# A change to a kernel

A Trainium2 kernel in raw Bass. Each change is traced through the code before it is run; then its result is given, and at the end why.

## The inputs

From the reference program:

~~~python
D_MODEL = 1024
BATCH = 1
SEQ = 256
DEPTH = 2
GRID_W = 64
CTX_LEN = 256
N_MIXERS = 4
EPS = 1e-6
ROPE_THETA = 10000.0
Q_BLOCK = 128
FNET_GROUPS = 8
FNET_GROUP_DIM = D_MODEL // FNET_GROUPS
DIFF_HEAD_DIM = 64
DIFF_HEADS = D_MODEL // (2 * DIFF_HEAD_DIM)
HGRN_EXPAND = 128
HGRN_HEADS = D_MODEL // HGRN_EXPAND
HGRN_HEAD_V = D_MODEL // HGRN_HEADS
HGRN_FORGET_DIM = HGRN_HEADS * HGRN_EXPAND
HGRN_CHUNK = 64
GQA_HEAD_DIM = 128
GQA_Q_HEADS = D_MODEL // GQA_HEAD_DIM
GQA_KV_HEADS = 2
GQA_GROUP = GQA_Q_HEADS // GQA_KV_HEADS
D_FF = -(-8 * D_MODEL // (3 * 256)) * 256
N_FNET_LAYERS = len(range(0, DEPTH, N_MIXERS))
N_DIFF_LAYERS = len(range(1, DEPTH, N_MIXERS))
N_HGRN_LAYERS = len(range(2, DEPTH, N_MIXERS))
N_GQA_LAYERS = len(range(3, DEPTH, N_MIXERS))
DEPTH_2 = 1
N_META = 16
MLA_HEADS = 8
MLA_NOPE = 128
MLA_ROPE = 64
MLA_V = 128
MLA_Q_RANK = 256
MLA_KV_RANK = 256
MLA_WIDTH = MLA_HEADS * MLA_V
ROPE_BASE = 10000.0
NA_HEADS = 16
NA_HEAD_DIM = 64
def setup_inputs(seed=0):
    out = dict(first_inputs(seed))
    for name, value in second_inputs(seed + 1).items():
        if name != "x":
            out[name + "_2"] = value
    return out
def setup_inputs(seed=0):
    import zlib
    import numpy as np
    out = dict(_drawn_inputs(seed))
    spreads = {}
    factors = {'fnet_b_out': 7.473,
     'diff_q_gain': 8.0,
     'diff_k_gain': 8.0,
     'diff_lambda': 2.975,
     'diff_subln_gain': 5.308,
     'norm_w_2': 5.962,
     'q_lat_norm_w_2': 8.0,
     'kv_lat_norm_w_2': 8.0,
     'mla_qn_w_2': 8.0,
     'mla_qpe_w_2': 8.0,
     'mla_kn_w_2': 8.0,
     'mla_kpe_w_2': 8.0,
     'na_q_norm_w_2': 8.0,
     'na_k_norm_w_2': 8.0,
     'na_meta_bias_2': 3.872}
    for name, (base, spread) in spreads.items():
        noise = np.random.default_rng([zlib.crc32(name.encode()), seed]).standard_normal(out[name].shape)
        drawn = base * np.exp(spread * noise) if base else spread * noise
        out[name] = jnp.asarray(drawn.astype(out[name].dtype))
    for name, factor in factors.items():
        out[name] = (out[name] * factor).astype(out[name].dtype)
    return out
~~~

## The kernel

This version passes the check below. Parts that the changes do not touch are left out, as marked.

~~~python
import math
from contextlib import ExitStack
import numpy as np
import concourse.bass as bass
from concourse import mybir
F32 = mybir.dt.float32
F32R = mybir.dt.float32r
ACT = mybir.ActivationFunctionType
ALU = mybir.AluOpType
AX_X = mybir.AxisListType.X
P = 128
D = 1024
KD = D // P
L = 256
# ... lines 15 to 24 left out
N_META = 16
L2 = L + N_META
MLA_HEADS, MLA_NOPE, MLA_ROPE, MLA_V, MLA_RANK = 8, 128, 64, 128, 256
NA_HEADS, NA_DIM, NA_WIN_R, NA_WIN_C = 16, 64, 8, 16
# ... lines 29 to 35 left out
IN_QLAT, IN_KVLAT, IN_KPE, IN_GMLA = 0, 256, 512, 576
# ... lines 37 to 45 left out
KEYS_W = 2 * NEAR + 2 * N_META
def shape_tables():
# ... lines 48 to 54 left out
    norm = 1.0 / math.sqrt(L * P)
# ... lines 56 to 85 left out
KEPT = sum(list(TABLE_COLS.values())[:N_KEPT])
# ... lines 87 to 94 left out
N_PAR = sum(PAR_ROWS.values())
N_ADA = 2 * 6 * KD
# ... lines 97 to 103 stand in the diff
        out[name] = at
        at += n
    out["end"] = at
    return out
G = slab_starts()
# ... lines 109 to 122 left out
    _group.update(first=len(ADA_SLABS), pairs_before=sum(x["n"] for x in ADA_GROUPS[:_g]))
    for _i, _slot in enumerate(_group["slots"]):
        ADA_SLABS.append(dict(group=_g, p=_i // 2, half=_i % 2, slot=_slot,
                              use=sum(x["slot"] == _slot for x in ADA_SLABS)))
# ... lines 127 to 132 left out
def build(nc, d, out):
    with ExitStack() as ctx:
        def sb(name, shape, dt=F32):
            return ctx.enter_context(nc.sbuf_tensor(name, shape, dt))
        def sem(name):
            return ctx.enter_context(nc.semaphore(name))
        ps = ctx.enter_context(nc.psum_tensor("ps", [P, 8, 512], F32))
        x_lat = sb("x_lat", [P, KD, L])
        x_ctx = sb("x_ctx", [P, KD, LC])
        x_meta = sb("x_meta", [P, KD, N_META])
        HW = L2 + L
        hh = sb("hh", [P, KD, HW], F32R)
        hl = sb("hl", [P, KD, HW], F32R)
        ah = sb("ah", [P, 2, HW], F32R)
        al = sb("al", [P, 2, HW], F32R)
        raw = sb("raw", [P, RAW_SLOTS, SLAB])
# ... lines 149 to 151 left out
        tab = sb("tab", [P, KEPT])
        ex = sb("ex", [P, 2, 2, 512])
        sq = sb("sq", [P, 2, HW])
        rstd = sb("rstd", [P, 2, HW])
        nrm = sb("nrm", [P, 2, HW])
        t1 = sb("t1", [P, L2])
        rows = big[:, 12000:12000 + 2 * P]
# ... lines 159 to 172 left out
        eps_c = sb("eps_c", [P, 1])
# ... lines 174 to 182 left out
        T, at = {}, 0
# ... lines 184 to 221 left out
        kn = view(4096, 8 * L2, "p (h n) -> p h n", h=8)
        kp = view(6272, L2)
# ... lines 224 to 229 stand in the diff
        ng = view(4352, 2048, "p (h n) -> p h n", h=8)
        runs = view(RUNS_AT, NA_HEADS * RUN, "p (h n) -> p h n", h=NA_HEADS)
        bias = view(6400 + 8 * KEYS_W, 4 * KEYS_W, "p (s n) -> p s n", s=4)
# ... lines 233 to 256 left out
        def par_of(name, k=0, n=1):
            at = N_ADA + PAR_AT[name] + k
            return par[:, at:at + n]
# ... lines 260 to 275 left out
        rounded = sem("half_rounded")
        split = sem("half_split")
# ... lines 278 to 295 left out
        s_added = sem("norm_squares_added")
        s_rstd = sem("norm_rstd")
# ... lines 298 to 303 stand in the diff
        s_f1s = sem("fnet_inner_scaled")
        s_f2 = sem("fnet_outer")
# ... lines 306 to 308 left out
        s_x = sem("x_updated")
# ... lines 310 to 314 left out
        s_unit = sem("unit_done")
        s_usq = sem("unit_squared")
        s_usum = sem("unit_summed")
        s_urs = sem("unit_rstd")
        s_unrm = sem("unit_normed")
        s_ucp = sem("unit_copied")
# ... lines 321 to 352 left out
        def positive(eng, s, value):
            if type(value) is int and value <= 0:
                return
            eng.wait_ge(s, value)
# ... lines 357 to 395 left out
        def load_slab(sp, g, at, src, k, n):
# ... lines 397 to 400 left out
            sp.dma_start(raw[:, at % RAW_SLOTS, 0:k * n].rearrange("p (k n) -> p k n", k=k),
                         src.rearrange("(k p) n -> p k n", p=P)).then_inc(landed[at % RAW_SLOTS], 16)
# ... lines 403 to 408 left out
        def round_next(act, q, n=1):
            for h in range(q, q + n):
                if h + AHEAD < 2 * G["end"]:
                    round_half(act, h + AHEAD, h + AHEAD)
        def split_next(dve, q, n=1):
            for h in range(q, q + n):
                if h + AHEAD < 2 * G["end"]:
                    split_low(dve, h + AHEAD, h + AHEAD)
        def mod_parts(layer, n, ctx_too):
# ... lines 418 to 420 left out
            if ctx_too:
                parts.append((lambda k: x_ctx[:, k, :], L, LC, lambda k: gsc[:, layer, n, k, 1:2],
                              lambda k: ada[:, layer, sec * KD + k, 1:2]))
# ... lines 424 to 429 stand in the diff
            "ffn1": (KD, D, mod_parts(1, 1, False), hh, hl),
            "second": (KD, D, [(lambda k: x_lat[:, k, :], 0, L, lambda k: par_of("norm_w", k), None),
# ... lines 432 to 437 left out
        BASE, SPLIT_BASE, at = {}, {}, 0
        at_s = 0
        for name, (tiles, *_rest) in NORMS.items():
            BASE[name], SPLIT_BASE[name] = at, at_s
            at += tiles
# ... lines 443 to 449 stand in the diff
        def added_before(name, k):
            return GATHERED.index(name) * (N_ADDED - 1) + max(k, 0)
        def norm_square(act, name, k):
            _, _, parts, _, _ = NORMS[name]
            b = BASE[name]
            if name in X_OF:
                act.wait_ge(s_x, X_OF[name] + k + 1)
            if name in GATHERED and k >= 2:
                act.wait_ge(s_added, added_before(name, max(k - 2, 1)))
            elif k >= 2:
                act.wait_ge(s_sum, b + k - 1)
            at = 0
            for src, _, w, _, _ in parts:
                ins = nc.scalar.activation(sq[:, k % 2, at:at + w], src(k), ACT.Square)
                at += w
            ins.then_inc(s_sq, 1)
        def norm_rstd(act, link, name):
            tiles, dim, parts, _, _ = NORMS[name]
            n = sum(p[2] for p in parts)
            act.wait_ge(s_sum, BASE[name] + tiles)
            for bank, a, b in SUMS[name]:
                ins = nc.scalar.activation(rstd[:, 1, a:b], ps[:, bank, 0:b - a], ACT.Ln, bias=eps_c[:, 0:1],
                                           scale=1.0 / dim)
            link(ins)
# ... lines 474 to 482 stand in the diff
                    ins = nc.scalar.activation(hi[:, k, off:off + w], norm_place(src, k, at, w), ACT.Identity,
                                               bias=shift(k) if shift else 0.0)
                    at += w
                ins.then_inc(s_hh, 1)
        def norm_act(act, link, name):
            for k in range(NORMS[name][0]):
                norm_square(act, name, k)
# ... lines 490 to 496 stand in the diff
            positive(dve, s_h, b)
            def scaled(k):
                if k >= 2:
                    dve.wait_ge(s_h, b + k - 1)
                at = 0
                for src, _, w, scale, _ in parts:
                    ins = nc.vector.scalar_tensor_tensor(out=norm_place(src, k, at, w), in0=src(k),
                                                         scalar=scale(k), in1=rstd[:, 0, at:at + w],
                                                         op0=ALU.mult, op1=ALU.mult)
                    at += w
                ins.then_inc(s_mul, 1)
            def shifted(k):
                dve.wait_ge(s_mul, b + k + 1)
                if hi is not None:
                    dve.wait_ge(s_hh, sb_ + k + 1)
                at = 0
                for part, off, w, _, shift in parts:
                    src = norm_place(part, k, at, w)
                    if hi is None:
                        ins = nc.vector.tensor_scalar(h32[:, k, off:off + w], src, shift(k), None, ALU.add)
                    else:
                        ins = nc.vector.scalar_tensor_tensor(
                            out=lo[:, k, off:off + w], in0=src, scalar=shift(k) if shift else 0.0,
                            in1=hi[:, k, off:off + w].bitcast(F32), op0=ALU.add, op1=ALU.subtract)
                    at += w
# ... lines 522 to 527 stand in the diff
        def squares_added(pool, name):
            n = sum(p[2] for p in NORMS[name][2])
            for k in range(1, N_ADDED):
                pool.wait_ge(s_sq, BASE[name] + k + 1)
# ... lines 532 to 536 left out
                nc.gpsimd.tensor_tensor(sq_acc[:, 0:n], first, sq[:, k % 2, 0:n], ALU.add).then_inc(s_added, 1)
        def norm_sum(pe, name, k):
            tiles, _, parts, _, _ = NORMS[name]
            if name in GATHERED and k < N_ADDED:
                if k == N_ADDED - 1:
                    pe.wait_ge(s_added, added_before(name, k))
                    bank, a, b = SUMS[name][0]
                    nc.tensor.matmul(ps[:, bank, 0:b - a], T["ones"], sq_acc[:, a:b], start=True, stop=False)\
                        .then_inc(s_sum, N_ADDED)
                return
            pe.wait_ge(s_sq, BASE[name] + k + 1)
            for bank, a, b in SUMS[name]:
                ins = nc.tensor.matmul(ps[:, bank, 0:b - a], T["ones"], sq[:, k % 2, a:b], start=(k == 0),
                                       stop=(k == tiles - 1))
            ins.then_inc(s_sum, 1)
# ... lines 552 to 554 left out
        def unit(kind, q, k, col, cols, width, frees, **kw):
            return dict(kind=kind, q=q, k=k, col=col, cols=cols, w=width, frees=frees, **kw)
        def seg(dst, a, b):
            return (dst, a, b)
        DIFF_UNITS, LAT_UNITS, GATE_UNITS, MLA_UNITS, NA_GATE_UNITS, NA_UNITS = [], [], [], [], [], []
        for h in range(8):
            DIFF_UNITS.append(unit("head", 2 * G["diff_k"] + h, KD, 0, P, NT, 1,
                                   red="half", dim=64, gain="dk", rope=("cos_d", "sin_d", L),
                                   out=[seg(dk[:, h, L:NT], L, NT)], dst=dk[:, h, 0:L]))
        for s in range(4):
            for h in (2 * s, 2 * s + 1):
                DIFF_UNITS.append(unit("head", 2 * DQ_G[s] + h % 2, KD, 0, P, L, 1,
                                       red="half", dim=64, gain="dq", rope=("cos_d", "sin_d", L), out=[],
                                       dst=dq[:, h, :]))
# ... lines 569 to 583 stand in the diff
            return [unit("head", q, 2, j * MLA_NOPE, P, L, 0, red="ones", dim=128, gain="qn", rope=None,
                         out=[seg(qn[:, 2 * f + j, :], 0, L)], src=0) for j in range(2)] + \
                   [unit("head", q, 2, 2 * MLA_NOPE, P, L, 1, red="half", dim=64, gain="qpe",
                         rope=("cos_m", "sin_m", L), out=[], dst=qp[:, f, :], src=0)]
        def key_value_units(h2):
            q = 2 * UKV_G[h2 // 2] + h2 % 2
            keys = [unit("head", q, 2, j * 256, P, L2, 0, red="ones", dim=128, gain="kn", rope=None,
                         out=[seg(kn[:, 2 * h2 + j, :], 0, L2)] if j == 0 else
                         [seg(kn[:, 2 * h2 + j, 0:N_META], L, L2), seg(kn[:, 2 * h2 + j, N_META:L2], 0, L)],
                         src=L) for j in range(2)]
            values = [unit("token", q, 2, None, 256, P if t < 2 else N_META, int(t == 2), tok=L + t * P, src=L,
                           dst=mv[:, t, h2 * 256:(h2 + 1) * 256] if t < 2 else
# ... lines 596 to 602 left out
        for s in range(4):
            second, third = na_v[s][1:]
# ... lines 605 to 616 left out
        for m in range(8):
            NA_UNITS.append(unit("head", 2 * G["naq"] + m, KD, 0, P, L, 1, red="half",
                                 dim=64, gain="naq", rope=None, out=[seg(nq[:, m, :], 0, L)]))
        for m in range(8):
            NA_UNITS.append(unit("head", 2 * G["nak"] + m, KD, 0, P, L2, 1, red="half",
                                 dim=64, gain="nak", rope=None,
                                 out=[seg(nkx[:, m, NEAR:NEAR + N_META], L, L2), seg(nkx[:, m, 0:NEAR], 0, NEAR),
                                      seg(nkx[:, m, NEAR + 2 * N_META:], L - NEAR, L)]))
        for u, bank in zip(na_v[3], (6, 5, 6)):
            NA_UNITS.append(dict(u, bank=bank))
        for m in range(8):
# ... lines 628 to 634 stand in the diff
                n_unit += 1
                n_mid += not u["frees"]
                u["mid"] = n_mid
                if u["kind"] == "head":
                    u["h"] = n_head
                    n_head += 1
                    if u["rope"]:
                        u["r"] = n_rope
                        n_rope += 1
# ... lines 644 to 649 stand in the diff
        ALL_UNITS = [u for phase in PHASES for u in phase]
        META_UNITS = [u for u in ALL_UNITS if u["kind"] == "meta"]
        last_in = {}
        for phase in PHASES:
# ... lines 654 to 660 left out
        def unit_out(u):
            bank = u["bank"]
            if u["kind"] == "token":
                return ps[0:u["w"], bank, 0:u["cols"]]
            return ps[0:u["cols"], bank, 0:u["w"]]
        def unit_done(eng, u):
            if u["frees"]:
                eng.wait_ge(used, u["q"] + 1)
            else:
                eng.wait_ge(s_unit, u["mid"])
        def unit_start(pe, u, first_of_half):
            if first_of_half:
                pe.wait_ge(split, u["q"] + 1)
            v = u["prev"]
            if v:
                if v["kind"] == "head":
# ... lines 677 to 686 stand in the diff
            o = unit_out(u) if u["kind"] != "meta" else None
            if u["kind"] == "meta":
                ins = nc.tensor.matmul(ps[32 * (k % 4):32 * (k % 4) + N_META, u["bank"], 0:256], x_meta[:, k, :],
                                       raw[:, q // 2 % RAW_SLOTS, k * 256:(k + 1) * 256], start=(k < 4), stop=(k >= 4))
            elif u["kind"] == "token":
                tok = slice(u["tok"], u["tok"] + u["w"])
                if u["col"] is None:
                    def cols(w):
                        return tile_of(w, q, 2, 512)[:, k, :].rearrange("p (h two e) -> p h two e", h=2,
                                                                        two=2)[:, :, 1, :]
                else:
                    def cols(w):
                        at = (q - 1) % SPLIT_SLOTS
                        return w[:, at:at + 2, k * P:(k + 1) * P]
                oo = o.rearrange("p (h e) -> p h e", h=2)
                nc.tensor.matmul(oo, mh[:, k, tok], cols(wh), start=first, stop=False)
                nc.tensor.matmul(oo, mh[:, k, tok], cols(wl), start=False, stop=False)
                ins = nc.tensor.matmul(oo, ml[:, k, tok], cols(wh), start=False, stop=last)
            elif q == 2 * G["kpe"] + 1:
                at = q - 1 + k // 4
                m = slice(off, off + u["w"])
                ins = product(o, tile_of(wh, at, 4, P)[:, k % 4, :], tile_of(wl, at, 4, P)[:, k % 4, :],
                              mh[:, k, m], ml[:, k, m], first, last)
            else:
                n = P if u["k"] == KD else (384 if q // 2 in UQ_G else 512)
                whv, wlv = tile_of(wh, q, u["k"], n), tile_of(wl, q, u["k"], n)
                c = slice(u["col"], u["col"] + u["cols"])
                m = slice(off, off + u["w"])
                ins = product(o, whv[:, k, c], wlv[:, k, c], mh[:, k, m], ml[:, k, m], first, last)
            if last:
                if u["frees"]:
# ... lines 718 to 723 stand in the diff
                if i == 0 and h_base is not None:
                    for u in phase[:2]:
                        unit_start(pe, u, True)
                    for k in range(KD):
                        pe.wait_ge(s_h, h_base + k + 1)
                        for u in phase[:2]:
                            unit_tile(u, k)
                elif before <= i < len(phase) and (i > 1 or h_base is None):
                    unit_start(pe, phase[i], i == 0 or phase[i - 1]["q"] != phase[i]["q"])
# ... lines 733 to 744 stand in the diff
                halves.append(phase[i - 1]["q"])
            if i < len(phase) and phase[i]["frees"]:
                halves.append(phase[i]["q"] + 1 - phase[i]["frees"])
            return halves
        def units_act(act, link, phase, halves=True):
            lag = phase[0]["lag"]
# ... lines 751 to 762 stand in the diff
                                ins = nc.scalar.activation(place, unit_out(u)[:, c * P:(c + 1) * P], f)
                        else:
# ... lines 765 to 778 stand in the diff
            unit_done(dve, u)
            part = [ps[32 * j:32 * j + N_META, u["bank"], 0:256] for j in range(4)]
            so_far = [x_ctx_flat[32 * j:32 * j + N_META, 5 * L:6 * L] for j in range(4)]
            positive(dve, s_meta, u["v"])
            link(nc.vector.tensor_copy(so_far[1], part[0]))
            for j in (1, 2):
                link(nc.vector.tensor_tensor(so_far[j + 1], part[j], so_far[j], ALU.add))
            nc.vector.tensor_tensor(u["dst"], part[3], so_far[3], ALU.add).then_inc(s_meta, 1)
        def units_dve(dve, link, mark, phase):
            lag = phase[0]["lag"]
            for i in range(len(phase) + lag):
                if i >= lag and phase[i - lag]["kind"] == "head":
                    u = phase[i - lag]
                    m = u["cols"]
                    o = unit_out(u)
                    dve.wait_ge(s_urs, u["h"] + 1)
                    outs = list(u["out"])
                    if u["rope"]:
                        w = u["rope"][2]
                        old = [v for v in ROPED if v["h"] == u["h"] - 2]
                        if old:
                            dve.wait_ge(s_urdy, old[0]["r"] + 1)
# ... lines 801 to 807 stand in the diff
                    u = phase[i - lag]
                    m = u["cols"]
                    cos, sin, w = u["rope"]
                    dve.wait_ge(s_unrm, u["h"] + 1)
# ... lines 812 to 819 left out
                    for r, n, place in places:
                        ins = nc.vector.tensor_tensor(place, t1[r, n], turned[r, n], ALU.add)
                    ins.then_inc(s_urdy, 1)
                if i < len(phase) and phase[i]["kind"] == "meta":
                    meta_summed(dve, link, phase[i])
                for q in halves_after(phase, i):
                    split_next(dve, q)
            done = [u for u in phase if u.get("rope")]
            if done:
                dve.wait_ge(s_urdy, done[-1]["r"] + 1)
        def chunk_plan(keys):
# ... lines 831 to 856 left out
        def att_pe(pe, a, tail, last_unit):
            for i in range(a["steps"] + 6):
# ... lines 859 to 870 left out
                if i % 2 == 1 and 0 <= (i - 5) // 2 < a["heads"]:
# ... lines 872 to 874 left out
                    if h == 0:
                        pe.wait_ge(s_ucp, 16)
# ... lines 877 to 887 left out
                if 2 <= i < a["steps"] + 2:
                    j0 = i - 2
                    pe.wait_ge(s_w, a["s0"] + j0 + 1)
                    if j0 == 1:
                        pe.wait_ge(s_ucp, 16)
# ... lines 893 to 1274 left out
        def outproj_pe(pe, halves, n, base, norm, first_wait, between=None, before=()):
# ... lines 1276 to 1294 left out
        X_FNET, X_FFN0, X_DIFF, X_FFN1 = 0, 8, 16, 24
        X_OF = {"ffn0": X_FNET, "diff": X_FFN0, "ffn1": X_DIFF, "second": X_FFN1}
# ... lines 1297 to 1300 left out
        def _(sp):
            def load(g, src, k, n):
                load_slab(sp, g, g, src, k, n)
            sp.dma_start(rows[0:N_PAR, P:2 * P], d["params"]).then_inc(s_rows, 16)
            sp.dma_start(tab[:, 0:FIRST], d["tables"][:, 0:FIRST]).then_inc(s_rows, 16)
            sp.dma_start(rows[0:N_ADA, 0:P], d["b_ada"]).then_inc(s_rows, 16)
# ... lines 1307 to 1372 left out
            with sp.Fori(0, 5) as i:
                for t in range(2):
# ... lines 1375 to 1383 stand in the diff
                load(NAV_G[s], w_in[0, :, IN_NAV + s * 256:IN_NAV + (s + 1) * 256], KD, 256)
            for s in range(4):
# ... lines 1386 to 1408 left out
        def _(pool):
# ... lines 1410 to 1413 left out
            def late_both(i, layer, col):
                for j in range(4):
                    if type(i) is int and i == 0:
                        pool.wait_ge(s_x, X_FNET + KD)
# ... lines 1418 to 1432 left out
            pool.dma_start(tab[:, FIRST:], d["tables"][:, FIRST:]).then_inc(s_tab, 16)
# ... lines 1434 to 1449 left out
            pool.wait_ge(s_ucp, na_v[2][1]["c"] + 1)
# ... lines 1451 to 1455 left out
            nc.gpsimd.memset(bias[:, :, NEAR + N_META:NEAR + 2 * N_META], MASKED).then_inc(s_gap, 1)
# ... lines 1457 to 1483 left out
        def _(act):
            def link(ins):
                a_count[0] += 1
                ins.then_inc(a_ch, 1)
                act.wait_ge(a_ch, a_count[0])
# ... lines 1489 to 1509 left out
            for part in range(2):
                c = slice(part * 512, (part + 1) * 512)
                for a in range(2):
                    nc.scalar.activation(half_sum[a][:, c], xin[:, 2 * a + 1, c], ACT.Copy,
                                         scale=tok_rstd[:, 2 * a + 1:2 * a + 2]).then_inc(s_second, 1)
# ... lines 1515 to 1522 left out
            for g in range(KD):
# ... lines 1524 to 1529 left out
                nc.scalar.activation(m[:, :, 0:P + 1:P],
                                     ps[:, b, 0:2 * P + 2].rearrange("p (s n) -> p s n", s=2)[:, :, 0:P + 1:P],
                                     ACT.Copy).then_inc(s_f2q, 1)
# ... lines 1533 to 1536 left out
                nc.scalar.activation(by_column(hh[:, g, 0:NT]), by_row(mixed[:, g % 2, :]), ACT.Copy).then_inc(s_f2a, 1)
            for m, q in enumerate(FNET_OUT_Q):
                act.wait_ge(used, q + 1)
                if m >= 2:
                    act.wait_ge(s_x, m - 1)
                nc.scalar.activation(ex[:, m % 2, 0, :], ps[:, m % 4, :], ACT.Identity, scale=1.0,
                                     bias=par_of("fnet_b", m)).then_inc(s_opa, 1)
# ... lines 1544 to 1554 left out
            def act_round(layer, k, at, n, q0):
                if type(k) is not int or k >= 2:
# ... lines 1557 to 1562 stand in the diff
                for k in range(2):
                    act_round(layer, k + 2, k, n, q0)
# ... lines 1565 to 1570 left out
                act_round(layer, 20, 20, n, q0)
                nc.scalar.activation(hh[:, 0, 0:n], big[:, 21 * n:22 * n], ACT.Copy).then_inc(s_ar, 1)
# ... lines 1573 to 1583 stand in the diff
            def first_rounds(layer, n, q0):
                act.wait_ge(s_act, layer * KF + 2)
# ... lines 1586 to 1623 left out
                for t in range(2):
                    ffn1_turn(2 * i + 1 + t, q1 + 4 + 4 * t)
# ... lines 1626 to 1634 stand in the diff
                ins = nc.scalar.activation(x_tok[:, 0, c * 512:(c + 1) * 512], ps[:, 4 + c, :], ACT.Copy)
            ins.then_inc(s_xta, 1)
# ... lines 1637 to 1646 left out
        def _(dve):
            def link(ins):
                v_count[0] += 1
                ins.then_inc(v_ch, 1)
                dve.wait_ge(v_ch, v_count[0])
            def mark(ins):
# ... lines 1653 to 1709 left out
            for k in range(KD):
                dve.wait_ge(s_turn, 3 + k)
                nc.vector.tensor_copy(by_column(x_lat[:, k, :]), by_row(ps[:, k % 2, 0:L])).then_inc(s_turn_v, 1)
# ... lines 1713 to 1734 left out
            def inner_scaled(g):
# ... lines 1736 to 1743 left out
                nc.vector.scalar_tensor_tensor(out=first, in0=ada[:, 0, g:g + 2, :], scalar=math.sqrt(L / P),
                                               in1=first, op0=ALU.mult, op1=ALU.add).then_inc(s_f1s, 2)
# ... lines 1746 to 1756 left out
            def outer_low(g):
                dve.wait_ge(s_f2a, g + 1)
                dve.wait_ge(s_f2d, g + 1)
                nc.vector.tensor_tensor(by_column(hl[:, g, 0:NT]), by_row(mixed[:, g % 2, :]),
                                        by_column(hh[:, g, 0:NT].bitcast(F32)), ALU.subtract).then_inc(s_f2v, 1)
# ... lines 1762 to 1804 left out
            for m, q in enumerate(FNET_OUT_Q):
                dve.wait_ge(s_opa, m + 1)
                add_gated(ex[:, m % 2, 0, :], 0, 2, m, L, 0, x_lat, 0)
                add_gated(ex[:, m % 2, 0, :], 0, 2, m, LC, L, x_ctx, 1).then_inc(s_x, 1)
# ... lines 1809 to 1815 left out
            def up_times_gate(i, j, n, tile, q):
                dve.wait_ge(used, q + 1)
                dve.wait_ge(s_silu, tile + 2 * i + j + 1)
                nc.vector.tensor_tensor(big[:, bass.ds(i * (2 * n) + j * n, n)], nrm[:, j, 0:n],
                                        ps[:, 2 + j, 0:n], ALU.mult).then_inc(s_act, 1)
            def act_split(layer, k, at, n, q0):
# ... lines 1822 to 1827 stand in the diff
                    late_out()
                    dve.wait_ge(s_adav, 24)
# ... lines 1830 to 1840 left out
                nc.vector.tensor_tensor(hl[:, 0, 0:n], big[:, 21 * n:22 * n], hh[:, 0, 0:n].bitcast(F32),
                                        ALU.subtract).then_inc(s_as, 1)
                for k in range(18, 20):
                    split_next(dve, q0 + k)
                for m in range(KD):
                    if m < KD - 1:
                        dve.wait_ge(s_fin, layer * (KD - 1) + m + 1)
                    else:
                        dve.wait_ge(used, q0 + KF)
                    ins = add_gated(ps[:, m, :], layer, 5, m, L, 0, x_lat, 0)
# ... lines 1851 to 1860 stand in the diff
                if j == 0 and not odd:
                    positive(dve, s_asum, batch)
# ... lines 1863 to 1911 left out
            for m in range(KD):
                q = 2 * G["diff_out"] + m
                dve.wait_ge(used, q + 1)
                add_gated(ps[:, m % 4, :], 1, 2, m, L, 0, x_lat, 0).then_inc(s_x, 1)
                split_next(dve, q)
            dve.wait_ge(s_x, X_DIFF + KD)
# ... lines 1918 to 1930 left out
                for t in range(2):
                    ffn1_turn(2 * i + 1 + t, q1 + 4 + 4 * t)
# ... lines 1933 to 1946 stand in the diff
            units_dve(dve, link, mark, NA_GATE_UNITS)
            units_dve(dve, link, mark, NA_UNITS[:-1])
# ... lines 1949 to 1961 left out
        def _(pe):
            def stay_awake(n, bank, operand, width):
                for _ in range(n):
                    nc.tensor.matmul(ps[:, bank, 0:width], operand[:, 0:P], operand[:, 0:width], start=True, stop=True)
# ... lines 1966 to 1969 left out
            nc.tensor.transpose(ps[:, 0, N_ADA:N_ADA + N_PAR], rows[0:N_PAR, P:2 * P],
                                T["ident"][0:N_PAR, 0:N_PAR]).then_inc(s_turn, 1)
# ... lines 1972 to 2096 left out
            for m in range(4, KD):
                q = FNET_OUT_Q[m]
                pe.wait_ge(split, q + 1)
                pe.wait_ge(s_x, X_FNET + m - 3)
# ... lines 2101 to 2129 left out
            def half_ffn(q, at, n, bank, h_base=None, between=None):
                order = [(m, k) for m in range(2) for k in range(KD)] if h_base is None else \
                    [(m, k) for k in range(KD) for m in range(2)]
                for m, k in order:
# ... lines 2134 to 2137 left out
                    if h_base is not None and m == 0:
                        pe.wait_ge(s_h, h_base + k + 1)
# ... lines 2140 to 2159 left out
            def ffn_out(layer, g0, n, norm, awake):
                q0 = 2 * g0
# ... lines 2162 to 2169 left out
                pe.wait_ge(split, q0 + KF)
                pe.wait_ge(s_as, (layer + 1) * KF)
                for m in range(KD):
# ... lines 2173 to 2179 left out
                        ins.then_inc(s_fin, 1)
                    else:
# ... lines 2182 to 2192 stand in the diff
                positive(pe, s_silu, i * 2)
                half_ffn(first, at, NT, 0, h_base, between)
# ... lines 2195 to 2210 left out
            pe.wait_ge(s_x, X_FFN0 + KD)
# ... lines 2212 to 2214 left out
            pe.wait_ge(s_ucp, 14)
# ... lines 2216 to 2234 left out
            ffn1_turn(0, q1, BASE["ffn1"])
            with pe.Fori(0, 5) as i:
# ... lines 2237 to 2254 stand in the diff
            units_pe(pe, MLA_UNITS)
            pe.wait_ge(s_urdy, ROPED[-1]["r"] + 1)
            pe.wait_ge(s_unrm, max(u["h"] for u in MLA_UNITS if u["kind"] == "head") + 1)
            pe.wait_ge(s_ucp, max(u["c"] for u in MLA_UNITS if "c" in u) + 1)
# ... lines 2259 to 2269 left out
            pe.wait_ge(s_unrm, max(u["h"] for u in NA_UNITS if u["kind"] == "head") + 1)
            pe.wait_ge(s_ucp, NA_GATE_UNITS[-1]["c"] + 1)
# ... lines 2272 to 2333 left out
~~~

## The check

Each version is built for the chip and then run in the instruction-level simulator with its race detector on. The run must end, and the outputs must be finite and agree with the reference within bounds. A version can fail by a data race, a semaphore race, a deadlock, NaN or inf, wrong values, a read of memory that it has not written, or a refusal by the build. The simulator fills memory that was never written with NaN and refuses most reads of bytes that still belong to an earlier tile.

## Change 1, to the kernel above

~~~diff
--- before.py
+++ after.py
@@ -97,7 +97,7 @@
 def slab_starts():
     stages = [("fnet_out", 4), ("ffn0_in", 22), ("ffn0_out", 11),
               ("diff_k", 4), ("diff_qv", 8), ("diff_out", 4), ("ffn1_in", 22), ("ffn1_out", 11),
-              ("kpe", 1), ("lat", 2), ("gmla", 4), ("mix", 7),
+              ("lat", 2), ("kpe", 1), ("gmla", 4), ("mix", 7),
               ("gna", 4), ("naq", 4), ("nak", 4), ("nav3", 1), ("out2", 8)]
     at, out = 0, {}
     for name, n in stages:
@@ -224,6 +224,7 @@
         mv = view(6544, 3072, "p (t e) -> p t e", t=3)
         mg = view(9616, 2048, "p (h n) -> p h n", h=8)
         lat32 = ex[:].rearrange("p a b c -> p (a b c)")[:, 0:2 * HW].rearrange("p (k n) -> p k n", k=2)
+        kpe_inverse = ex[:].rearrange("p a b c -> p (a b c)")[:, 2 * HW + L2:2 * HW + 2 * L2]
         kpe_turned = ex[:].rearrange("p a b c -> p (a b c)")[:, 2 * HW:2 * HW + L2]
         nq = view(0, 2048, "p (h n) -> p h n", h=8)
         nkx = view(6400, 8 * KEYS_W, "p (h n) -> p h n", h=8)
@@ -298,6 +299,9 @@
         s_mul = sem("norm_scaled")
         s_hh = sem("norm_rounded")
         s_h = sem("norm_out")
+        s_early = sem("unnormed_rows_rounded")
+        s_rows2 = sem("unnormed_rows_split")
+        s_latq = sem("query_latent_scaled")
         s_f1 = sem("fnet_inner")
         s_f1a = sem("fnet_inner_out_act")
         s_f1v = sem("fnet_inner_out_dve")
@@ -424,6 +428,16 @@
             return parts
         def meta_of(k):
             return x_meta[:, k, :]
+        EARLY = HW - L
+        def early_round(act, k):
+            act.wait_ge(s_x, X_OF["second"] + k + 1)
+            nc.scalar.activation(hh[:, k, EARLY:HW], x_lat[:, k, :], ACT.Copy,
+                                 scale=par_of("norm_w", k)).then_inc(s_early, 1)
+        def early_split(dve, k):
+            dve.wait_ge(s_early, k + 1)
+            nc.vector.scalar_tensor_tensor(out=hl[:, k, EARLY:HW], in0=x_lat[:, k, :], scalar=par_of("norm_w", k),
+                                           in1=hh[:, k, EARLY:HW].bitcast(F32), op0=ALU.mult,
+                                           op1=ALU.subtract).then_inc(s_rows2, 1)
         NORMS = {
             "ffn0": (KD, D, mod_parts(0, 1, True), hh, hl),
             "diff": (KD, D, mod_parts(1, 0, True), hh, hl),
@@ -443,7 +457,7 @@
             at_s += tiles if _rest[2] is not None else 0
         ORDER = list(NORMS)
         SUMS = {"ffn0": [(5, 0, NT)], "diff": [(0, 0, NT)], "ffn1": [(7, 0, L)],
-                "second": [(0, 0, L2)], "lat": [(7, 0, L), (6, L, HW)]}
+                "second": [(3, 0, L2)], "lat": [(7, 0, L), (6, L, HW)]}
         GATHERED = ["ffn0", "diff", "ffn1", "second"]
         N_ADDED = KD - 2
         sq_acc = big[:, 13312:13824]
@@ -474,9 +488,11 @@
             nc.scalar.activation(rstd[:, 0, 0:n], rstd[:, 1, 0:n], ACT.Exp, scale=-0.5).then_inc(s_rstd, 1)
         def norm_place(src, k, at, w):
             return src(k) if src is meta_of else nrm[:, k % 2, at:at + w]
-        def norm_round(act, name):
+        def norm_round(act, name, between=None):
             tiles, _, parts, hi, _ = NORMS[name]
             for k in range(tiles):
+                if between:
+                    between(k)
                 act.wait_ge(s_mul, BASE[name] + k + 1)
                 at = 0
                 for src, off, w, _, shift in parts:
@@ -490,7 +506,7 @@
             norm_rstd(act, link, name)
             if NORMS[name][3] is not None:
                 norm_round(act, name)
-        def norm_dve(dve, name):
+        def norm_dve(dve, name, between=None):
             tiles, _, parts, hi, lo = NORMS[name]
             b, sb_ = BASE[name], SPLIT_BASE[name]
             dve.wait_ge(s_rstd, ORDER.index(name) + 1)
@@ -522,6 +538,8 @@
                 ins.then_inc(s_h, 1)
             scaled(0)
             for k in range(tiles):
+                if between:
+                    between(k)
                 if k + 1 < tiles:
                     scaled(k + 1)
                 shifted(k)
@@ -569,15 +587,17 @@
             for t in range(4):
                 DIFF_UNITS.append(unit("token", 2 * DV_G[s] + 1, KD, 0, 256, P, 2 * (t == 3), tok=t * P,
                                        dst=dv[:, t, s * 256:(s + 1) * 256]))
+        for m in range(2):
+            LAT_UNITS.append(unit("latent", 2 * G["lat"] + m, KD, 0, P, L, 1, src=EARLY, rows=(hh, hl),
+                                  dst=lat32[:, m, 0:L]))
+        for m in range(2):
+            LAT_UNITS.append(unit("copy", 2 * G["lat"] + 2 + m, KD, 0, P, L2, 1, dst=lat32[:, m, L:HW]))
         LAT_UNITS.append(unit("head", 2 * G["kpe"] + 1, KD, 0, P, L2, 2, red="half", dim=64,
                               gain="kpe", rope=("cos_m", "sin_m", L2), out=[],
                               dst=[(slice(0, 64), slice(0, L2), kp[0:64, :]),
                                    (slice(64, P), slice(0, L), kp[64:P, N_META:L2]),
                                    (slice(64, P), slice(L, L2), kp[64:P, 0:N_META])]))
-        for m in range(2):
-            LAT_UNITS.append(unit("copy", 2 * G["lat"] + m, KD, 0, P, L, 1, dst=lat32[:, m, 0:L]))
-        for m in range(2):
-            LAT_UNITS.append(unit("copy", 2 * G["lat"] + 2 + m, KD, 0, P, L2, 1, dst=lat32[:, m, L:HW]))
+        KPE = LAT_UNITS[-1]
         hd = MLA_NOPE + MLA_ROPE
         def query_units(f):
             q = 2 * UQ_G[f // 2] + f % 2
@@ -628,7 +648,7 @@
             NA_GATE_UNITS.append(unit("silu", 2 * G["gna"] + m, KD, 0, P, L, 1, dst=ng[:, m, :]))
         DIFF_UNITS[-2]["bank"], DIFF_UNITS[-1]["bank"] = 6, 5
         PHASES = [DIFF_UNITS, LAT_UNITS, GATE_UNITS, MLA_UNITS, NA_GATE_UNITS, NA_UNITS]
-        n_unit = n_head = n_rope = n_copy = n_mid = n_meta = 0
+        n_unit = n_head = n_rope = n_copy = n_mid = n_meta = i_latent = 0
         for phase in PHASES:
             for u in phase:
                 u["u"] = n_unit
@@ -644,6 +664,9 @@
                 elif u["kind"] == "meta":
                     u["v"] = n_meta
                     n_meta += 1
+                elif u["kind"] == "latent":
+                    u["latent"] = i_latent
+                    i_latent += 1
                 else:
                     u["c"] = n_copy
                     n_copy += 1
@@ -677,10 +700,12 @@
                     pe.wait_ge(s_unrm, v["h"] + 1)
                 elif v["kind"] == "meta":
                     pe.wait_ge(s_meta, v["v"] + 1)
+                elif v["kind"] == "latent":
+                    pe.wait_ge(s_latq, v["latent"] + 1)
                 else:
                     pe.wait_ge(s_ucp, v["c"] + 1)
         def unit_tile(u, k):
-            mh, ml = (ah, al) if "src" in u else (hh, hl)
+            mh, ml = u.get("rows", (ah, al) if "src" in u else (hh, hl))
             off = u.get("src", 0)
             q = u["q"]
             first, last = k == 0, k == u["k"] - 1
@@ -718,6 +743,32 @@
                     ins.then_inc(used, u["frees"])
                 else:
                     ins.then_inc(s_unit, 1)
+        def square_of(u):
+            if u is KPE:
+                return t1[0:u["cols"], 0:u["w"]]
+            return sq[0:u["cols"], u["h"] % 2, 0:u["w"]]
+        def inverse_of(u):
+            if u is KPE:
+                return kpe_inverse[0:u["cols"], 0:u["w"]]
+            return rstd[0:u["cols"], u["h"] % 2, 0:u["w"]]
+        def unit_sum(pe, u):
+            h, m = u["h"], u["cols"]
+            pe.wait_ge(s_usq, h + 1)
+            positive(pe, s_urs, h - 1)
+            nc.tensor.matmul(ps[0:m, 3 + h % 2, 0:u["w"]], T[u["red"]][0:m, 0:m],
+                             square_of(u), start=True, stop=True).then_inc(s_usum, 1)
+        def unit_square(act, u):
+            unit_done(act, u)
+            positive(act, s_usum, u["h"] - 1)
+            nc.scalar.activation(square_of(u), unit_out(u), ACT.Square).then_inc(s_usq, 1)
+        def unit_inverse(act, link, u):
+            m, w = u["cols"], u["w"]
+            act.wait_ge(s_usum, u["h"] + 1)
+            positive(act, s_unrm, u["h"] - 1)
+            inverse = inverse_of(u)
+            link(nc.scalar.activation(inverse, ps[0:m, 3 + u["h"] % 2, 0:w], ACT.Ln,
+                                      bias=eps_c[0:m, 0:1], scale=1.0 / u["dim"]))
+            nc.scalar.activation(inverse, inverse, ACT.Exp, scale=-0.5).then_inc(s_urs, 1)
         def units_pe(pe, phase, h_base=None, before=0):
             lag = phase[0]["lag"]
             for i in range(len(phase) + lag):
@@ -733,12 +784,7 @@
                     for k in range(phase[i]["k"]):
                         unit_tile(phase[i], k)
                 if i >= lag and phase[i - lag]["kind"] == "head":
-                    u = phase[i - lag]
-                    h, m = u["h"], u["cols"]
-                    pe.wait_ge(s_usq, h + 1)
-                    positive(pe, s_urs, h - 1)
-                    nc.tensor.matmul(ps[0:m, 3 + h % 2, 0:u["w"]], T[u["red"]][0:m, 0:m],
-                                     sq[0:m, h % 2, 0:u["w"]], start=True, stop=True).then_inc(s_usum, 1)
+                    unit_sum(pe, phase[i - lag])
         def halves_after(phase, i):
             halves = []
             if 1 <= i <= len(phase) and phase[i - 1]["frees"] == 2:
@@ -751,12 +797,11 @@
             for i in range(len(phase) + lag):
                 if i < len(phase):
                     u = phase[i]
-                    unit_done(act, u)
                     if u["kind"] == "head":
-                        positive(act, s_usum, u["h"] - 1)
-                        nc.scalar.activation(sq[0:u["cols"], u["h"] % 2, 0:u["w"]], unit_out(u),
-                                             ACT.Square).then_inc(s_usq, 1)
-                    elif u["kind"] != "meta":
+                        unit_square(act, u)
+                    else:
+                        unit_done(act, u)
+                    if u["kind"] not in ("head", "meta", "latent"):
                         f = ACT.Silu if u["kind"] == "silu" else ACT.Copy
                         if type(u["dst"]) is list:
                             for c, place in enumerate(u["dst"]):
@@ -765,14 +810,7 @@
                             ins = nc.scalar.activation(u["dst"], unit_out(u), f)
                         ins.then_inc(s_ucp, 1)
                 if i >= lag and phase[i - lag]["kind"] == "head":
-                    u = phase[i - lag]
-                    m, w = u["cols"], u["w"]
-                    act.wait_ge(s_usum, u["h"] + 1)
-                    positive(act, s_unrm, u["h"] - 1)
-                    inverse = rstd[0:m, u["h"] % 2, 0:w]
-                    link(nc.scalar.activation(inverse, ps[0:m, 3 + u["h"] % 2, 0:w], ACT.Ln,
-                                              bias=eps_c[0:m, 0:1], scale=1.0 / u["dim"]))
-                    nc.scalar.activation(inverse, inverse, ACT.Exp, scale=-0.5).then_inc(s_urs, 1)
+                    unit_inverse(act, link, phase[i - lag])
                 for q in halves_after(phase, i) if halves else ():
                     round_next(act, q)
         def meta_summed(dve, link, u):
@@ -801,7 +839,7 @@
                         outs.append((nrm[0:m, u["h"] % 2, 0:w], 0, w))
                     for dst, a, b in outs:
                         ins = nc.vector.scalar_tensor_tensor(
-                            out=dst, in0=o[:, a:b], scalar=par_of(u["gain"])[0:m, :], in1=rstd[0:m, u["h"] % 2, a:b],
+                            out=dst, in0=o[:, a:b], scalar=par_of(u["gain"])[0:m, :], in1=inverse_of(u)[:, a:b],
                             op0=ALU.mult, op1=ALU.mult)
                     ins.then_inc(s_unrm, 1)
                 if i >= lag and phase[i - lag].get("rope"):
@@ -1375,9 +1413,9 @@
                     ffn1(i, 2 * i + 1 + t, G["ffn1_in"] + 2 + 2 * t)
             ffn_out_all(1, G["ffn1_out"])
             w_in = d["w_in_2"]
-            load(G["kpe"], w_in[0, :, IN_KPE:IN_KPE + MLA_ROPE], KD, MLA_ROPE)
             load(G["lat"], w_in[0, :, IN_QLAT:IN_QLAT + 256], KD, 256)
             load(G["lat"] + 1, w_in[0, :, IN_KVLAT:IN_KVLAT + 256], KD, 256)
+            load(G["kpe"], w_in[0, :, IN_KPE:IN_KPE + MLA_ROPE], KD, MLA_ROPE)
             for s in range(4):
                 load(G["gmla"] + s, w_in[0, :, IN_GMLA + s * 256:IN_GMLA + (s + 1) * 256], KD, 256)
             def na_value_load(s):
@@ -1557,6 +1595,11 @@
                     act.wait_ge(used, k + (q0 - 1))
                 nc.scalar.activation(ah[:, at % 2, 0:n], big[:, bass.ds(k * n, n)], ACT.Copy)\
                     .then_inc(s_ar, 1)
+            def key_rounds(k):
+                if k == 5:
+                    for u in LAT_UNITS[:2]:
+                        unit_done(act, u)
+                        round_next(act, u["q"])
             def ffn_out(layer, g0, n, norm):
                 q0 = 2 * g0
                 exp_and_ln()
@@ -1573,11 +1616,14 @@
                 for k in range(18, 20):
                     round_next(act, q0 + k)
                 for m in range(KD):
+                    if layer == 1:
+                        early_round(act, m)
                     norm_square(act, norm, m)
-                round_next(act, q0 + 20)
+                round_next(act, q0 + 20, 2 if layer == 1 else 1)
                 norm_rstd(act, link, norm)
-                norm_round(act, norm)
-                round_next(act, q0 + 21)
+                norm_round(act, norm, key_rounds if layer else None)
+                if layer == 0:
+                    round_next(act, q0 + 21)
             act.wait_ge(s_hh, KD)
             nc.scalar.preload_act_table(ACT.Silu)
             q = 2 * G["ffn0_in"]
@@ -1626,9 +1672,16 @@
             for t in (9, 10):
                 ffn1_turn(t, q1 + 4 * t)
             ffn_out(1, G["ffn1_out"], L, "second")
-            units_act(act, link, LAT_UNITS)
-            act.wait_ge(s_ucp, LAT_UNITS[-1]["c"] + 1)
-            norm_act(act, link, "lat")
+            units_act(act, link, LAT_UNITS[2:4])
+            act.wait_ge(s_ucp, LAT_UNITS[3]["c"] + 1)
+            act.wait_ge(s_latq, 2)
+            for k in range(2):
+                norm_square(act, "lat", k)
+            unit_square(act, KPE)
+            round_next(act, KPE["q"] - 1, 2)
+            norm_rstd(act, link, "lat")
+            unit_inverse(act, link, KPE)
+            norm_round(act, "lat")
             act.wait_ge(s_xt, 1)
             act.wait_ge(s_h, BASE["second"] + KD)
             for c in range(2):
@@ -1822,6 +1875,14 @@
                 dve.wait_ge(s_ar, k + (layer * KF + 1))
                 nc.vector.tensor_tensor(al[:, at % 2, 0:n], big[:, bass.ds(k * n, n)],
                                         ah[:, at % 2, 0:n].bitcast(F32), ALU.subtract).then_inc(s_as, 1)
+            def query_latent(k):
+                if k in (0, 3):
+                    u = LAT_UNITS[k // 3]
+                    unit_done(dve, u)
+                    nc.vector.tensor_tensor(u["dst"], unit_out(u), rstd[:, 0, 0:L], ALU.mult).then_inc(s_latq, 1)
+                elif k == 5:
+                    for u in LAT_UNITS[:2]:
+                        split_next(dve, u["q"])
             def ffn_out(layer, g0, n, norm):
                 q0 = 2 * g0
                 if layer == 0:
@@ -1851,10 +1912,17 @@
                     if layer == 0:
                         ins = add_gated(ps[:, m, :], layer, 5, m, LC, L, x_ctx, 1)
                     ins.then_inc(s_x, 1)
-                split_next(dve, q0 + 20)
-                dve.wait_ge(s_x, (X_FFN1 if layer else X_FFN0) + KD)
-                norm_dve(dve, norm)
-                split_next(dve, q0 + 21)
+                    if layer == 1 and m >= 1:
+                        early_split(dve, m - 1)
+                if layer == 0:
+                    split_next(dve, q0 + 20)
+                    dve.wait_ge(s_x, X_FFN0 + KD)
+                    norm_dve(dve, norm)
+                    split_next(dve, q0 + 21)
+                else:
+                    early_split(dve, KD - 1)
+                    split_next(dve, q0 + 20, 2)
+                    norm_dve(dve, norm, query_latent)
             norm_dve(dve, "ffn0")
             q = 2 * G["ffn0_in"]
             def late_products(j, odd, base, batch, landed_count, both):
@@ -1933,14 +2001,16 @@
             for t in (9, 10):
                 ffn1_turn(t, q1 + 4 * t)
             ffn_out(1, G["ffn1_out"], L, "second")
+            units_dve(dve, link, mark, LAT_UNITS[2:4])
             dve.wait_ge(s_xt, 1)
             dve.wait_ge(s_h, BASE["second"] + KD)
             for c in range(2):
                 ins = nc.vector.tensor_copy(x_tok[:, 1, c * 512:(c + 1) * 512], ps[:, 6 + c, :])
             ins.then_inc(s_xtv, 1)
+            split_next(dve, KPE["q"] - 1, 2)
+            norm_dve(dve, "lat")
+            units_dve(dve, link, mark, LAT_UNITS[-1:])
             link(nc.vector.memset(mv[0:32 + N_META, 2, :], 0.0))
-            units_dve(dve, link, mark, LAT_UNITS)
-            norm_dve(dve, "lat")
             units_dve(dve, link, mark, GATE_UNITS)
             units_dve(dve, link, mark, MLA_UNITS)
             mla_dve(dve, link, mark)
@@ -2182,11 +2252,12 @@
                         ins.then_inc(used, 2)
                     if m >= 2 and m - 2 < N_ADDED - 1:
                         norm_sum(pe, norm, m - 2)
-                pe.wait_ge(s_x, X_OF[norm] + 2)
-                stay_awake(awake[0], 1, tab, 2 * P)
-                for k in range(N_ADDED - 1, KD):
-                    norm_sum(pe, norm, k)
-                stay_awake(awake[1], 7, tab, 2 * P)
+                if layer == 0:
+                    pe.wait_ge(s_x, X_OF[norm] + 2)
+                    stay_awake(awake[0], 1, tab, 2 * P)
+                    for k in range(N_ADDED - 1, KD):
+                        norm_sum(pe, norm, k)
+                    stay_awake(awake[1], 7, tab, 2 * P)
             q = 2 * G["ffn0_in"]
             def ffn0_turn(i, at, h_base=None, between=None):
                 first = i * 4 + q
@@ -2237,18 +2308,29 @@
                 for t in range(2):
                     ffn1_turn(2 * i + 1 + t, q1 + 4 + 4 * t)
             ffn_out(1, G["ffn1_out"], L, "second", (3, 0))
+            for u in LAT_UNITS[:2]:
+                unit_start(pe, u, True)
+            for k in range(KD):
+                pe.wait_ge(s_rows2, k + 1)
+                for u in LAT_UNITS[:2]:
+                    unit_tile(u, k)
+                if k == 4:
+                    for j in range(N_ADDED - 1, KD):
+                        norm_sum(pe, "second", j)
             pe.wait_ge(s_x, X_FFN1 + KD)
             for t in range(2):
                 for m in range(KD):
                     ins = nc.tensor.transpose(ps[:, 4 + 2 * t + m // 4, m % 4 * P:(m % 4 + 1) * P],
                                               x_lat[:, m, t * P:(t + 1) * P], T["ident"])
             ins.then_inc(s_xt, 1)
-            units_pe(pe, LAT_UNITS, BASE["second"])
-            unit_start(pe, GATE_UNITS[0], True)
-            for k in range(KD):
-                unit_tile(GATE_UNITS[0], k)
+            units_pe(pe, LAT_UNITS[2:-1], BASE["second"])
+            for u in (KPE, GATE_UNITS[0]):
+                unit_start(pe, u, True)
+                for k in range(KD):
+                    unit_tile(u, k)
             pe.wait_ge(s_xtv, 1)
             norm_pe(pe, "lat")
+            unit_sum(pe, KPE)
             units_pe(pe, GATE_UNITS, before=1)
             pe.wait_ge(s_h, BASE["lat"] + 2)
             pe.wait_ge(s_xta, 1)
~~~

### Trace

1. The hunks, in order.
- Slab order becomes lat, kpe, gmla; the SP loads follow it.
- `kpe_inverse` is a new view of `ex`.
- New semaphores are `s_early`, `s_rows2` and `s_latq`.
- `early_round` and `early_split` write `hh`/`hl` columns EARLY:HW.
- The "second" sum moves from bank 0 to bank 3.
- `norm_round` and `norm_dve` get `between`.
- LAT_UNITS becomes latent, latent, copy, copy, KPE.
- "latent" units get their own numbering, wait and `rows`.
- `square_of` and `inverse_of` send KPE to `t1` and `kpe_inverse`; unit_sum, unit_square and unit_inverse are factored out.
- ACT gains `key_rounds`; DVE gains `query_latent`.
- The ffn_out tails differ by layer.
- The ACT, DVE and PE main sequences around the latents are rewritten.

2. Do the early rows collide? HW = 272 + 256 = 528 and EARLY = 272. ffn_out of layer 1 uses `hh[:, 0, 0:n]` with n = 256, and "second" writes columns 0:272. The early rows take 272:528, so they are disjoint. `early_round` waits s_x at 24 + k + 1, and `early_split` waits `s_early`. `ACT.Copy` with a [P,1] scale already appears with `tok_rstd`. Nothing collides.

3. Is the deferred scale right? "second" has shift None, so W^T(x·w·rstd) = rstd·W^T(x·w). `query_latent` multiplies by `rstd[:, 0, 0:L]`, and x_lat is the part at 0. `norm_dve` has waited s_rstd by then. The later `norm_rstd` of "lat" overwrites rstd only after ACT waits `s_latq` 2. The values hold.

4. Space in `ex`: lat32 takes 0:1056, kpe_turned 1056:1328, kpe_inverse 1328:1600, and `ex` has 2048 columns. `t1` is 272 wide, as KPE needs. KPE's square is read by the PE before s_usum, s_urs follows, and only then do the KPE rope steps start. The printed lines keep them ordered.

5. PSUM bank 3 for "second": the single matmul of gathered squares waits s_added for k = 5, whose square waited s_x 24 + 6. Bank 3 was added at m = 3, so it has been read. KPE has h = 16 (sixteen DIFF heads), and its sum also goes to bank 3. That is after ACT's Ln of "second", through s_h. The latent units' banks are assigned in left-out lines, so no claim is made there. If they are 0 and 1, s_rows2 ≥ 1 comes from `early_split(0)`, which DVE issues after the m = 1 addition.

6. Can the latents deadlock? PE needs s_rows2 up to 8, and all eight are issued before DVE enters `norm_dve`. At k = 4 PE waits for s_sq and s_added of "second". ACT's early_round and norm_square need only s_x. DVE at between(0) waits for LAT_UNITS[0], whose tiles depend on s_rows2 and those sums alone. ACT at k = 5 waits for both latents, which are also finished. No cycle appears.

7. Rounding coverage on ACT. After the loops come q0+20 and q0+21. `key_rounds` at k = 5 covers 2·lat and 2·lat+1. `units_act(LAT_UNITS[2:4])` covers 2·lat+2 and +3. `round_next(act, KPE["q"] - 1, 2)` covers KPE's two halves. KPE is then handled by `unit_square` and `unit_inverse`, which round nothing. Each half is rounded once.

8. Splitting coverage on DVE. q0+20 and +21 come from `split_next(dve, q0 + 20, 2)`. The two latent halves come from `query_latent(5)`, and the two copy halves from `units_dve(..., LAT_UNITS[2:4])`. Then `split_next(dve, KPE["q"] - 1, 2)` takes the two KPE halves. After `norm_dve(dve, "lat")` comes `units_dve(dve, link, mark, LAT_UNITS[-1:])`. Does that call split again?

9. `units_dve` has no `halves` argument, and its loop body ends in an unconditional `for q in halves_after(phase, i): split_next(dve, q)`. Take phase = [KPE], frees = 2.
- At i = 0, the test `i < len(phase) and phase[i]["frees"]` appends q + 1 − 2 = q − 1.
- At i = 1 (lag ≥ 1), `phase[i - 1]["frees"] == 2` appends q.

So halves KPE.q−1+AHEAD and KPE.q+AHEAD are split a second time. Even with lag 0 the first repeats. The bound `h + AHEAD < 2 * G["end"]` does not stop it, since gmla, mix and the rest follow.

10. What do the repeats do? The body of `split_low` is left out. By its name and by PE's `pe.wait_ge(split, u["q"] + 1)` it writes the low part of half h into its `wl` slot and increments `split`. Let H = KPE.q−1+AHEAD. The first split brings `split` to H+1, the next to H+2. As far as the wait on `split` goes, PE may then read H's `wl`. DVE later writes that same slot again, after norm_dve of "lat", and PE's wait on H+1 was already met by the first write. That wait does not hold PE back from reading while the second write lands.

11. The count is also shifted from there on. After the repeats `split` stands at H+4 when only halves up to H+1 are split. PE's wait of H+3 for half H+2 is met before half H+2 exists in `wl`, so PE can read the slot while DVE writes it, or read the old half. Every later gate, MLA and NA half keeps this surplus of two. If raw slots are released on `split`, a DMA may also overwrite a slab DVE still reads; that wait is in left-out lines.

12. Could this become a hang instead? `split` is only awaited with ≥, so a surplus releases waits and does not block them. `rounded` for the repeated halves was already reached. Since only DVE increments it in these lines, the first symptom is unordered access to `wl`, ahead of wrong numbers.

13. Remaining places: `LAT_UNITS[2:4][0]["lag"]` needs lag on a non-first unit; that assignment is left out. The mv memset moves later but stays before the MLA units.

14. Weighing: latents, banks and scales hold as far as they are printed. The doubled split of KPE's two halves is certain on every schedule. It leaves PE reads of `wl` with nothing ordering them against DVE writes. The race detector should report that before the outputs are compared, with wrong values as the lesser alternative.

Verdict before the run: it fails with a data race (chance of passing: 10 in 100).

### Result

The version failed with a data race.

~~~text
RaceCondition: Single-core race (core 0)
READ(raw) without proper synchronization with prior op WRITE(raw) that updates slab_landed_2 to 384, but this READ only waited on slab_landed_2 >= 368. The prior op is SDMA packets on HWDGE queue of SP (qSPDynamicHW) engines 0,1,2,3,4,5,6,7,8,9,10,11,12,13,14,15 (#125 on engine 0).
Prior Instruction I-443 :  SP DMACopy wait:S[half_split]>=182 out=[dt.float32@raw_set+4096:[[8192, 128], [768, 2], [1, 768]]] in=[dt.float32@in_w_uq_2_set:[[1536, 128], [196608, 2], [1, 768]]] queue=qSPDynamicHW mode=Copy oob_is_err=True cce_op=AluOpType.bypass single_packet=False ant_dge_precooked=True  update:S[slab_landed_2]+=16
Current Instruction I-5135 : DVE TensorTensor wait:S[half_rounded]>=181 out=[dt.float32r@wl_set:[[4096, 128], [1, 1024]]] in=[dt.float32@raw_set+4096:[[8192, 128], [256, 8], [1, 128]], dt.float32@wh_set:[[4096, 128], [1, 1024]]] op=AluOpType.subtract  update:S[half_split]++1
~~~

## Trying a fix

Steps 9 to 11 found it. With AHEAD = 4, KPE's q - 1 = 176 repeats half 180: I-5135 waits half_rounded 181. I-443 legitimately refills raw slot 2 at half_split 182. The repair must split once; suppressing the helper's splits keeps the explicit, earlier ones.

~~~diff
--- before.py
+++ after.py
@@ -823,5 +823,5 @@
                 link(nc.vector.tensor_tensor(so_far[j + 1], part[j], so_far[j], ALU.add))
             nc.vector.tensor_tensor(u["dst"], part[3], so_far[3], ALU.add).then_inc(s_meta, 1)
-        def units_dve(dve, link, mark, phase):
+        def units_dve(dve, link, mark, phase, halves=True):
             lag = phase[0]["lag"]
             for i in range(len(phase) + lag):
@@ -861,5 +861,5 @@
                 if i < len(phase) and phase[i]["kind"] == "meta":
                     meta_summed(dve, link, phase[i])
-                for q in halves_after(phase, i):
+                for q in halves_after(phase, i) if halves else ():
                     split_next(dve, q)
             done = [u for u in phase if u.get("rope")]
@@ -2010,5 +2010,5 @@
             split_next(dve, KPE["q"] - 1, 2)
             norm_dve(dve, "lat")
-            units_dve(dve, link, mark, LAT_UNITS[-1:])
+            units_dve(dve, link, mark, LAT_UNITS[-1:], halves=False)
             link(nc.vector.memset(mv[0:32 + N_META, 2, :], 0.0))
             units_dve(dve, link, mark, GATE_UNITS)
~~~

Halves 180 and 181 are now split once, before the "lat" norm, so half_split again equals the number of finished halves and the refill of raw slot 2 follows the last read. The early splits stay in place, so no wait loses its increment. The later mv memset still precedes the splits of the key and value halves. What remains is a hidden fault in unit banks, ex or lag, which rest on omitted lines. Chance of passing: 77 in 100.

The patched version failed with a data race.

~~~text
RaceCondition: Single-core race (core 0)
WRITE(nrm) without proper synchronization with prior op READ(nrm) which is DVE instruction #904, but this WRITE is only synchronized with DVE instructions through #903.
Prior Instruction I-5128 : DVE TensorScalarPtr wait:S[norm_rounded]>=33 out=[dt.float32r@al_set:[[1056, 128], [1, 256]]] in=[dt.float32@nrm_set:[[1056, 128], [1, 256]], 0, dt.float32@ah_set:[[1056, 128], [1, 256]]] op0=AluOpType.add reverse0=False op1=AluOpType.subtract reverse1=False apply_transpose=False is_tensor_scalar_addr=False is_scalar_tensor_tensor=True is_tensor_tensor_scan=False negate_second_output=False 
[cut]
~~~

### A second try, on top of the first

The first fault is gone: I-5135's repeated split no longer occurs. A second one that it hid now shows. I-5128 waits norm_rounded 33, which is the "lat" norm's tile 0 after 32 earlier tiles, so it is the first part of shifted(0), reading nrm[:, 0]. The message is cut before the writer. DVE reached #903, likely scaled(1), through s_mul in shifted(1), but nothing waits on the two s_h increments. KPE has h = 16, so its moved units_dve writes nrm[0:m, 0, 0:w] next, and its s_urs comes from ACT and PE work that never follows s_h. The change set this off by placing KPE's units_dve after norm_dve "lat". A wait for both s_h increments before that call supplies the missing order and keeps the move.

~~~diff
--- before.py
+++ after.py
@@ -2010,4 +2010,5 @@
             split_next(dve, KPE["q"] - 1, 2)
             norm_dve(dve, "lat")
+            dve.wait_ge(s_h, BASE["lat"] + 2)
             units_dve(dve, link, mark, LAT_UNITS[-1:], halves=False)
             link(nc.vector.memset(mv[0:32 + N_META, 2, :], 0.0))
~~~

Both s_h increments come from DVE instructions already issued, so the wait cannot block forever, and it covers every read of nrm by the "lat" norm, #904 included. ACT's reads were already ordered by s_hh. KPE's square and inverse use t1 and kpe_inverse, behind s_usum and s_urs. The remaining risk is another reuse of ex, t1 or a PSUM bank whose order rests on omitted lines. Chance of passing: 77 in 100.

The patched version passed the check.

The pass confirms that the three halves edits and the `s_h` wait suffice together; the second patch was not run alone, and the patched version was not run on a chip. Both faults are cured. `BASE["lat"] + 1` would cover `nrm[:, 0]`; `+ 2` also holds KPE for tile 1. "nothing waits on the two s_h increments" is false: PE has `pe.wait_ge(s_h, BASE["lat"] + 2)`; DVE had none. AHEAD = 4 was inferred, its line being left out. The writer in the second message was inferred too, since the message is cut; the pass with the added wait bears it out. The first try's "What remains is a hidden fault in unit banks, ex or lag" was wrong: what remained was in `nrm`, and its order could be read from printed lines.

## Why change 1 failed

A raw slot whose slab no "meta" unit reads may be refilled once its halves are counted as split, so each half may be split only once. SP's wait on `half_split` gives that rule. Before the change no explicit split took the two halves that KPE's unit loop splits, so the loop's own splits of them were the only ones.

The second rule concerns `nrm`: a write to a slot needs a wait that covers its earlier reads, in the check even when both stand on DVE. Before the change `units_dve(dve, link, mark, LAT_UNITS)` stood before `norm_dve(dve, "lat")` and after `dve.wait_ge(s_h, BASE["second"] + KD)`, which covers the reads of the norms before it. KPE's write of slot 0 therefore came ahead of the lat norm's use of it. No run on a chip tested this second fault.

A chip would be exposed to the repeated split too: only a semaphore orders a DMA against DVE. The repeat can put the next slab's bytes into `wl`, and the surplus of two releases later waits early (not run).

The trace in hindsight. Steps 8 and 9 decided it: the unconditional loop repeats both halves.

Step 12, "the first symptom is unordered access to `wl`", and step 14, "The race detector should report that", are false. The first reported pair is a DMA's write of `raw` and DVE's read of it.

Step 11 named the overwritten slab only as a possibility. It needs no surplus: the correct count of 182 already frees the slot.

Step 6, "depend on s_rows2 and those sums alone", is false: `unit_start` also waits `split` and the previous unit. Its "ACT's early_round and norm_square need only s_x" is false too: for "second", `norm_square` also waits `s_added` from k = 2 on.

Steps 10 and 11 rested on the unprinted `split_low` and slab release. The first message settles both: the split updates `half_split` and reads `raw`, and SP waits on `half_split`. The patched version lacks the surplus.

The trace missed the reuse of `nrm` slot 0 by KPE after the lat norm. The second run showed it, and the added `s_h` wait orders it.

To carry over. When read-ahead work is pulled out of a unit loop, check on each engine that the loop no longer performs it. A repeat can read a source slot that the counts of the first splits have already released for refill. When a unit is moved behind a norm, check also that its writes wait for that norm's reads of the shared scratch.
